# A change to a kernel

A Trainium2 kernel in raw Bass. Each change is traced through the code before it is run; then its result is given, and at the end why.

## The inputs

From the reference program:

~~~python
D_MODEL = 1024
BATCH = 1
SEQ = 512
DEPTH = 1
DEC_BATCH = 8
DEC_SEQ = 16
PAST_LEN = 256
CHUNK = 64
EPS = 1e-6
ROPE_BASE = 10000.0
RET_HEADS = 8
RET_DK = 64
RET_DV = 64
MLA_HEADS = 8
MLA_NOPE = 64
MLA_ROPE = 32
MLA_V = 64
MLA_Q_RANK = 256
MLA_KV_RANK = 256
Q_BLOCK = 128
RET_QK_W = RET_HEADS * RET_DK
RET_V_W = RET_HEADS * RET_DV
MLA_OUT_W = MLA_HEADS * MLA_V
MIX_W = RET_V_W + MLA_OUT_W
IN_COLS = 2 * RET_QK_W + 2 * RET_V_W + MLA_Q_RANK + MLA_KV_RANK + MLA_ROPE
PEER_HEADS = 8
PEER_N_KEYS = 128
PEER_N_EXPERTS = PEER_N_KEYS * PEER_N_KEYS
PEER_DK = 256
PEER_TOPK = 16
PEER_BLOCK = 256
kernel_name = 'hybrid_retention_mla_peer_stream'
_drawn_inputs = setup_inputs
def setup_inputs(seed: int = 0) -> dict:
    key = jax.random.key(seed)
    ks = jax.random.split(key, 20)
    f32 = jnp.float32
    def nrm(k, shape, scale):
        return jax.random.normal(k, shape, f32) * scale
    def gain(k, shape):
        return 1.0 + 0.02 * jax.random.normal(k, shape, f32)
    return {
        'x_prompt': nrm(ks[0], (BATCH, SEQ, D_MODEL), 1.0),
        'x_sample': nrm(ks[1], (DEC_BATCH, DEC_SEQ, D_MODEL), 1.0),
        'cache_mla_ckv': nrm(ks[2], (DEPTH, DEC_BATCH, PAST_LEN, MLA_KV_RANK), 1.0),
        'cache_mla_krope': nrm(ks[3], (DEPTH, DEC_BATCH, PAST_LEN, MLA_ROPE), 1.0),
        'state_retention': nrm(ks[4], (DEPTH, DEC_BATCH, RET_HEADS, RET_DK, RET_DV), 0.5),
        'ln1_w': gain(ks[5], (DEPTH, D_MODEL)),
        'w_in': nrm(ks[6], (DEPTH, D_MODEL, IN_COLS), D_MODEL ** -0.5),
        'ret_gn_w': gain(ks[7], (DEPTH, RET_V_W)),
        'mla_q_norm_w': gain(ks[8], (DEPTH, MLA_Q_RANK)),
        'mla_w_uq': nrm(ks[9], (DEPTH, MLA_Q_RANK, MLA_HEADS, MLA_NOPE + MLA_ROPE), MLA_Q_RANK ** -0.5),
        'mla_kv_norm_w': gain(ks[10], (DEPTH, MLA_KV_RANK)),
        'mla_w_uk': nrm(ks[11], (DEPTH, MLA_KV_RANK, MLA_HEADS, MLA_NOPE), MLA_KV_RANK ** -0.5),
        'mla_w_uv': nrm(ks[12], (DEPTH, MLA_KV_RANK, MLA_HEADS, MLA_V), MLA_KV_RANK ** -0.5),
        'w_o': nrm(ks[13], (DEPTH, MIX_W, D_MODEL), MIX_W ** -0.5),
        'ln2_w': gain(ks[14], (DEPTH, D_MODEL)),
        'peer_w_q': nrm(ks[15], (DEPTH, D_MODEL, PEER_HEADS * PEER_DK), D_MODEL ** -0.5),
        'peer_sub_keys': nrm(ks[16], (DEPTH, PEER_HEADS, 2, PEER_N_KEYS, PEER_DK // 2), (PEER_DK // 2) ** -0.5),
        'peer_u': nrm(ks[17], (DEPTH, PEER_N_EXPERTS, D_MODEL), D_MODEL ** -0.5),
        'peer_v': nrm(ks[18], (DEPTH, PEER_N_EXPERTS, D_MODEL), PEER_HEADS ** -0.5),
        'lnf_w': gain(ks[19], (D_MODEL,)),
    }
def setup_inputs(seed=0):
    import zlib
    import numpy as np
    out = dict(_drawn_inputs(seed))
    spreads = {}
    factors = {'ret_gn_w': 13.089,
     'mla_q_norm_w': 7.588,
     'mla_kv_norm_w': 2.736,
     'lnf_w': 22.76,
     'ln2_w': 13.378}
    for name, (base, spread) in spreads.items():
        noise = np.random.default_rng([zlib.crc32(name.encode()), seed]).standard_normal(out[name].shape)
        drawn = base * np.exp(spread * noise) if base else spread * noise
        out[name] = jnp.asarray(drawn.astype(out[name].dtype))
    for name, factor in factors.items():
        out[name] = (out[name] * factor).astype(out[name].dtype)
    return out
~~~

## The kernel

This version passes the check below. Parts that the changes do not touch are left out, as marked.

~~~python
from contextlib import ExitStack
import numpy as np
import concourse.bass as bass
from concourse import mybir
F32 = mybir.dt.float32
U32 = mybir.dt.uint32
ALU = mybir.AluOpType
ACT = mybir.ActivationFunctionType
AX_X = mybir.AxisListType.X
P = 128
D_MODEL = 1024
SEQ = 512
DEC_BATCH = 8
DEC_SEQ = 16
PAST = 256
CHUNK = 64
EPS = 1e-6
HEADS = 8
HD = 64
# ... lines 20 to 23 left out
PROMPT_TILES = SEQ // P
TILES = PROMPT_TILES + 1
SAMPLE = PROMPT_TILES
KD = D_MODEL // P
KEYS = 128
TOPK = 16
EXPERTS = KEYS * KEYS
HP = 2 * HEADS
PICKS = HEADS * TOPK
SLOTS = 8
ROUNDS = PICKS // SLOTS
GROUP = 2
GROUPS = SLOTS // GROUP
SCALE = float(QD) ** -0.5
OFF_Q, OFF_K, OFF_V, OFF_G = 0, 512, 1024, 1536
# ... lines 39 to 64 stand in the diff
    return range(before, before + slot_units(t)[step])
def log_decay():
    return np.log1p(-np.exp2(-5.0 - np.arange(HEADS)))
def tables():
    pos = np.concatenate([np.arange(SEQ), PAST + np.tile(np.arange(DEC_SEQ), DEC_BATCH)]).astype(np.float32)
# ... lines 70 to 84 left out
    own = (i[:, None] // DEC_SEQ == np.arange(DEC_BATCH)[None, :]).astype(np.float64)
    q_prompt = np.exp(lg[None, :] * (i[:, None] + 1.0))
    q_sample = np.exp(lg[None, :] * (s[:, None] + 1.0))[:, :, None] * own[:, None, :]
# ... lines 88 to 91 left out
    out = dict(cos64=cos64, sin64=sin64, cos32=cos32, sin32=sin32, d_prompt=d_prompt, d_sample=d_sample,
               q_prompt=q_prompt, q_sample=q_sample, k_prompt=k_prompt, k_sample=k_sample, own=own,
               s_decay=np.tile(np.exp(lg * P)[None, :], (HD, 1)), ident=np.eye(P),
               count16=np.tile(np.arange(TOPK)[None, :], (P, 1)))
    return {k: np.ascontiguousarray(v.astype(np.float32)) for k, v in out.items()}
def build(nc, a, out):
    g_sample = [float(np.exp(v * DEC_SEQ)) for v in log_decay()]
    ctx = ExitStack()
    with ctx:
        def sb(name, shape, dt=F32):
            return ctx.enter_context(nc.sbuf_tensor(name, shape, dt))
        def sem(name):
            return ctx.enter_context(nc.semaphore(name))
# ... lines 105 to 108 left out
        PJ, MIX, R = 0, 3104, 4128
# ... lines 110 to 120 left out
        q_sample = sb("q_sample", [P, HEADS, DEC_BATCH])
        k_prompt = sb("k_prompt", [P, HEADS])
        k_sample = sb("k_sample", [P, HEADS])
        own = sb("own", [P, DEC_BATCH])
        s_decay = sb("s_decay", [HD, HEADS])
        count16 = sb("count16", [P, TOPK])
        ident = sb("ident", [P, P])
        ln1 = sb("ln1", [P, KD])
# ... lines 129 to 137 left out
        st_in = [keys_all[0:HD, 512 * i:512 * i + 512].rearrange("p (b e) -> p b e", b=DEC_BATCH) for i in range(2)]
        st_out = [keys_all[0:HD, 1024 + 512 * i:1536 + 512 * i].rearrange("p (b e) -> p b e", b=DEC_BATCH)
                  for i in range(2)]
        state = sb("state", [HD, HEADS, HD])
        hbuf = sb("hbuf", [P, 2, D_MODEL])
        xn2 = sb("xn2", [P, 2, D_MODEL])
        eidx = sb("eidx", [P, 2, PICKS], U32)
        gate = sb("gate", [P, 2, PICKS])
# ... lines 146 to 151 left out
        ssq1 = sb("ssq1", [P, TILES])
        rstd1 = sb("rstd1", [P, TILES])
        stat = sb("stat", [P, 64])
        def wv(lo, n, parts=P, dt=None):
            return work[0:parts, lo:lo + n]
        def three(ap, k):
            return ap.rearrange("p (k n) -> p k n", k=k)
        flat_rows = rows[:, :, :].rearrange("p s n -> p (s n)")
        xt = three(flat_rows[:, 0:TILES * D_MODEL], KD)
        win = [three(flat_rows[:, 5120 + 4096 * i:9216 + 4096 * i], KD) for i in range(2)]
        stage = three(flat_rows[:, 13312:13312 + 4 * 512], 4)
        xs = three(wv(R, TILES * D_MODEL), TILES)
        sq_junk = wv(R + TILES * D_MODEL, D_MODEL)
# ... lines 165 to 168 left out
        q_t = three(wv(R + 2048, 1024, HD), HEADS)
        k_t = three(wv(R + 3072, 1024, HD), HEADS)
        s_td = [three(wv(R + 4096 + 512 * i, 512), 4) for i in range(2)]
        kdec = wv(R + 5120, 512)
        ret_o = wv(R + 5632, 512)
        osq = wv(R + 6144, 512)
        vmask = [three(wv(R + 6656 + 512 * i, 512), DEC_BATCH) for i in range(2)]
        ost = [three(wv(R + 7680, 512), DEC_BATCH)] * 2
# ... lines 177 to 193 left out
        mix_t = three(wv(R + 1728, 1024), KD)
        ca_t = [three(wv(PJ + 1536 * i, 512), 2) for i in range(2)]
        ca = [three(wv(PJ + 1536 * i + 512, 512), 2) for i in range(2)]
        ca_r = [wv(PJ + 1536 * i + 1024, 256, ROPE) for i in range(2)]
        ca_n = [wv(PJ + 1536 * i + 1280, 256, DEC_SEQ) for i in range(2)]
# ... lines 199 to 213 stand in the diff
        def f4(i, parts=P):
            return F[i][0:parts, :].rearrange("p (k n) -> p k n", k=4)
        def f8(i, parts=P):
            return F[i][0:parts, :].rearrange("p (k n) -> p k n", k=8)
        xt_in, xs_in, consts_in, small_in = (sem("xt0_in"), sem("xt_in")), sem("xs_in"), sem("consts_in"), sem("small_in")
        win_in = [sem(f"win_in{i}") for i in range(2)]
        stored = [sem(f"stored{i}") for i in range(4)]
        pj_in, xres_in, wblk_in = sem("pj_in"), sem("xres_in"), [sem(f"wblk_in{i}") for i in range(WB)]
        dmask_in = sem("dmask_in")
        st_landed = [sem(f"st_landed{i}") for i in range(2)]
        st_stored = [sem(f"st_stored{i}") for i in range(2)]
        keys_in = [sem(f"keys_in{i}") for i in range(2)]
        values_in = [sem(f"values_in{i}") for i in range(2)]
        outs_done = sem("outs_done")
        new_ckv_out = sem("new_ckv_out")
        y_out = sem("y_out")
        sq_done, ms1, root1, rstd1_ok = sem("sq_done"), sem("ms1"), sem("root1"), sem("rstd1_ok")
        xt_ok, mm_in, ev_in = sem("xt_ok"), sem("mm_in"), sem("ev_in")
        dve_step, act_step = sem("dve_step"), sem("act_step")
        qk_ok, tr_qk, ev_qk = sem("qk_ok"), sem("tr_qk"), sem("ev_qk")
        mm_s, ev_s, mm_oi, mm_os, mm_up = sem("mm_s"), sem("ev_s"), sem("mm_oi"), sem("mm_os"), sem("mm_up")
        mm_ss, ev_ss, mm_su, ev_su, vm_ok = sem("mm_ss"), sem("ev_ss"), sem("mm_su"), sem("ev_su"), sem("vm_ok")
        kd_ok, state_ok = sem("kd_ok"), sem("state_ok")
        ms_gn, root_gn, eg_ok = sem("ms_gn"), sem("root_gn"), sem("eg_ok")
        y_ok = sem("y_ok")
        ms_c, root_c, c_ok, kpe_ok = sem("ms_c"), sem("root_c"), sem("c_ok"), sem("kpe_ok")
        tr_c, ev_c, mm_pe, qpe_ok = sem("tr_c"), sem("ev_c"), sem("mm_pe"), sem("qpe_ok")
        mm_qn, ev_qn, tr_pe, ev_pe, mm_ql, ev_ql = (sem("mm_qn"), sem("ev_qn"), sem("tr_pe"), sem("ev_pe"),
                                                    sem("mm_ql"), sem("ev_ql"))
        mm_sc, nm_ok, exp_ok, p_ok = sem("mm_sc"), sem("nm_ok"), sem("exp_ok"), sem("p_ok")
        tr_p, ev_pt, mm_pv, ev_pv = sem("tr_p"), sem("ev_pt"), sem("mm_pv"), sem("ev_pv")
        mm_mo, ev_mo, tr_mix, ev_mix, mm_wo, h_ok = (sem("mm_mo"), sem("ev_mo"), sem("tr_mix"), sem("ev_mix"),
                                                     sem("mm_wo"), sem("h_ok"))
        wblk_used = sem("wblk_used")
        ms_2, root_2, x2_ok, tr_x2, ev_x2 = sem("ms_2"), sem("root_2"), sem("x2_ok"), sem("tr_x2"), sem("ev_x2")
        ev_pq, mm_ps, ev_ps = sem("ev_pq"), sem("mm_ps"), sem("ev_ps")
        bd_ok, be_ok, picks_ok = sem("bd_ok"), sem("be_ok"), sem("picks_ok")
        idx_here, rows_free = sem("idx_here"), sem("rows_free")
        rows_in = [sem(f"rows_in{i}") for i in range(SLOTS)]
        xps_ok, dot_ok, gel_ok, wgt_ok, diag_ok = (sem("xps_ok"), sem("dot_ok"), sem("gel_ok"), sem("wgt_ok"),
                                                   sem("diag_ok"))
# ... lines 255 to 269 stand in the diff
        def pieces(t):
            return [(P * j, min(P, nkeys(t) - P * j)) for j in range((nkeys(t) + P - 1) // P)]
        block = ctx.enter_context(nc.Block())
        @block.sync
# ... lines 274 to 280 stand in the diff
            for dst, name in ((q_prompt, "q_prompt"), (k_prompt, "k_prompt"), (k_sample, "k_sample"), (own, "own"),
                              (s_decay, "s_decay"), (count16, "count16"), (ident, "ident"), (gnw, "gn"),
                              (qnw, "qn"), (kvw, "kvn"), (ln2, "ln2"), (lnf, "lnf")):
                sp.dma_start(dst[:, :], a[name]).then_inc(consts_in, 16)
            sp.dma_start(xt[:, :, P:], a["x_t"][:, :, P:]).then_inc(xt_in[1], 16)
            sp.dma_start(w_uq[:, :, :], a["w_uq"].rearrange("(k p) n -> p k n", p=P)).then_inc(small_in, 16)
            sp.dma_start(w_ukt[:, :, :], a["w_ukt"]).then_inc(small_in, 16)
            sp.dma_start(w_uv[:, :, :], a["w_uv"].rearrange("(k p) n -> p k n", p=P)).then_inc(small_in, 16)
            sp.dma_start(subk[:, :, :], a["subk"]).then_inc(small_in, 16)
# ... lines 290 to 357 left out
            sp.wait_ge(y_out, 16 * TILES)
            sp.wait_ge(outs_done, 16 * (1 + SAMPLE + TILES))
            for i in range(2):
                sp.wait_ge(st_stored[i], 16 * HEADS // 2)
        @block.gpsimd
        def _(pool):
            for n in range(12):
                cb = n % 6
                if n >= 2:
                    pool.wait_ge(mm_in, n - 1 if n <= 7 else 6 + SAMPLE * (n - 7))
                pool.dma_start(win[n % 2][:, :, 0:width[cb]],
                               a["w_in"][:, 512 * cb:512 * cb + width[cb]].rearrange("(k p) n -> p k n", p=P)
                               ).then_inc(win_in[n % 2], 16)
            pool.wait_ge(mm_in, NIN)
# ... lines 372 to 379 stand in the diff
                        pool.nop(nofuse=True)
                        nc.gpsimd.tensor_copy(cur[:, half, :], eidx[:, t % 2, bass.ds(r2 * (2 * SLOTS) + half * SLOTS, SLOTS)]
                                              ).then_inc(idx_here, 1)
                        pool.wait_ge(idx_here, j + 1)
                        for s in range(SLOTS):
                            pool.wait_ge(rows_free, j * SLOTS + s + 1)
                            pool.nop(nofuse=True)
                            nc.gpsimd.indirect_dma_start(
                                rows[:, s, :], None, a["uv"], bass.IndirectOffsetOnAxis(cur[:, half, s:s + 1], 0)
                            ).then_inc(rows_in[s], 16)
# ... lines 390 to 409 stand in the diff
                pe.wait_ge(qk_ok, t + 1)
                for g in range(4):
# ... lines 412 to 415 left out
            def ret_scores(t):
# ... lines 417 to 422 left out
            def ret_sums(t):
# ... lines 424 to 431 left out
                if t < SAMPLE:
                    if t >= 1:
                        pe.wait_ge(state_ok, t)
                        for h in range(HEADS):
                            last = mm(f8(3)[:, h, :], q_t[:, h, :], state[:, h, :], start=True, stop=True)
                        last.then_inc(mm_os, 1)
                    for h in range(HEADS):
# ... lines 439 to 456 stand in the diff
                pe.wait_ge(c_ok, t + 1)
                pe.wait_ge(kpe_ok, t + 1)
# ... lines 459 to 461 left out
                tr(F[3][0:ROPE, 0:P], kpe, ident[:, :]).then_inc(tr_c, 1)
            def q_rope(t):
# ... lines 464 to 467 left out
            def q_nope(t):
# ... lines 469 to 474 left out
            def q_lat(t, k):
# ... lines 476 to 492 left out
            def scores(t, u):
# ... lines 494 to 504 left out
                else:
                    pe.wait_ge(keys_in[u % 2], 32 * (u // 2 + 1))
                    cut = slice(DEC_SEQ * u, DEC_SEQ * u + DEC_SEQ)
# ... lines 508 to 538 left out
            def values_up(t):
# ... lines 540 to 545 left out
            def turn_mix(t):
# ... lines 547 to 554 left out
            def w_o(t, i):
# ... lines 556 to 564 left out
            def turn_x2(t):
# ... lines 566 to 571 left out
            def query(t, i):
# ... lines 573 to 601 left out
            def add_pick(j, s):
                pe.wait_ge(diag_ok, j * SLOTS + s + 1)
# ... lines 604 to 608 left out
            def unit(number):
# ... lines 610 to 612 left out
                for i in range(GROUP):
                    pick = number * GROUP + i
# ... lines 615 to 634 stand in the diff
                        q_rope(t)
                    elif step == "q_nope":
                        q_nope(t)
                    elif step == "q_lat":
# ... lines 639 to 663 left out
            with pe.Fori(0, ROUNDS) as r:
                for s in range(SLOTS):
                    add_pick(r + SAMPLE * ROUNDS, s)
# ... lines 667 to 680 stand in the diff
                act.wait_ge(mm_in, n + 1)
                if n >= 10:
                    act.wait_ge(stored[n % 4], 16 * ((n - 6) // 4))
                dst = pj[:, 512 * cb:512 * cb + width[cb]] if t == 0 else stage[:, n % 4, 0:width[cb]]
                nc.scalar.activation(dst, banks[n % 4][:, 0:width[cb]], ACT.Copy, scale=rstd1[:, t:t + 1]
                                     ).then_inc(ev_in, 1)
                if t >= 1:
                    act.wait_ge(ev_in, n + 1)
# ... lines 689 to 694 stand in the diff
                    dst = (q_t, q_t, k_t, k_t)[g][:, 4 * (g % 2):4 * (g % 2) + 4, :]
                    copy(dst, f4(g, HD)).then_inc(ev_qk, 1)
                nc.scalar.activation(sgm, pj[:, OFF_G:OFF_G + 512], ACT.Exp, scale=-1.0).then_inc(eg_ok, 1)
# ... lines 698 to 702 left out
            def turn_c(t):
# ... lines 704 to 707 left out
                copy(rt, F[3][0:ROPE, 0:P]).then_inc(ev_c, 1)
            def q_nope(t):
# ... lines 710 to 712 left out
            def q_lat(t, k):
# ... lines 714 to 721 left out
            def exps(t, u):
# ... lines 723 to 727 left out
                nc.scalar.activation(prob[u % 2][:, 0:nk], F[u % 2][:, 0:nk], ACT.Exp, scale=SCALE,
                                     bias=stat[:, 24 + u % 2:25 + u % 2],
                                     accum_out=stat[:, 26 + u % 2:27 + u % 2]).then_inc(exp_ok, 1)
# ... lines 731 to 750 left out
            def values_up(t):
                act.wait_ge(mm_mo, t + 1)
                copy(mix[:, 512:1024], F[0][:, :]).then_inc(ev_mo, 1)
            def turn_mix(t):
# ... lines 755 to 757 left out
            def turn_x2(t):
# ... lines 759 to 761 left out
            def copy_queries(t, g):
                act.wait_ge(wblk_used, t * (KD + HP) + KD + 4 * g + 4)
                copy(pq_t[:, 4 * g:4 * g + 4, :], f4(3 if g % 2 == 0 else 0)).then_inc(ev_pq, 1)
# ... lines 765 to 776 stand in the diff
                                         ).then_inc(wgt_ok, 1)
                for i in range(GROUP):
                    s = GROUP * g + i
                    act.wait_ge(wgt_ok, j * SLOTS + s + 1)
                    act.wait_ge(rows_free, j * SLOTS + s + 1 + SLOTS - DR)
                    nc.scalar.activation(diag[:, s % DR, :], ident[:, :], ACT.Copy, scale=wgt[:, s:s + 1]
                                         ).then_inc(diag_ok, 1)
            def finish(t):
                act.wait_ge(rows_free, SLOTS + PICKS * (t + 1))
                act.wait_ge(dot_ok, GROUPS * ROUNDS * (t + 1))
                nc.scalar.activation(xps[:, :], acc[:, :], ACT.Square, accum_out=stat[:, 36:37]).then_inc(sq_f, 1)
                act.wait_ge(ms_f, t + 1)
                nc.scalar.activation(stat[:, 38:39], stat[:, 37:38], ACT.Sqrt).then_inc(root_f, 1)
# ... lines 790 to 807 stand in the diff
                        act.wait_ge(ms_gn, t + 1)
                        nc.scalar.activation(stat[:, 8:16], stat[:, 0:8], ACT.Sqrt).then_inc(root_gn, 1)
                    elif step == "latents":
                        act.wait_ge(ms_c, t + 1)
                        nc.scalar.activation(stat[:, 18:20], stat[:, 16:18], ACT.Sqrt).then_inc(root_c, 1)
# ... lines 813 to 829 left out
                    elif step == "norm2":
                        act.wait_ge(ms_2, t + 1)
                        nc.scalar.activation(stat[:, 31:32], stat[:, 30:31], ACT.Sqrt).then_inc(root_2, 1)
                    elif step == "turn_x2":
                        turn_x2(t)
                    elif step == "query":
                        if i % 2 == 1 and i < HEADS:
# ... lines 837 to 851 stand in the diff
        def _(dve):
            v = nc.vector
            steps = [0]
            def link(ins):
                steps[0] += 1
                ins.then_inc(dve_step, 1)
                dve.wait_ge(dve_step, steps[0])
            def row(ap, n):
                return ap.unsqueeze(2).to_broadcast([ap.shape[0], ap.shape[1], n])
            def mid(ap, n):
                return ap.unsqueeze(1).to_broadcast([ap.shape[0], n, ap.shape[1]])
            def rotate(dst, src, tmp, cos, sin, heads, half):
# ... lines 864 to 866 left out
                c, sn = mid(cos, heads), mid(sin, heads)
                v.tensor_tensor(d[:, :, 0, :], s[:, :, 0, :], c, ALU.mult)
                v.tensor_tensor(m[:, :, 0, :], s[:, :, 1, :], sn, ALU.mult)
                v.tensor_tensor(d[:, :, 1, :], s[:, :, 1, :], c, ALU.mult)
# ... lines 871 to 892 stand in the diff
                dve.wait_ge(qk_ok, t + 1)
                kd = k_sample if t == SAMPLE else k_prompt
                v.tensor_tensor(three(kdec, HEADS), three(qk[:, 512:1024], HEADS), row(kd[:, :], HD), ALU.mult
                                ).then_inc(kd_ok, 1)
            def ret_scores(t):
                if t == SAMPLE:
                    dve.wait_ge(dmask_in, 16)
# ... lines 900 to 922 stand in the diff
                    link(v.tensor_tensor(ret_o, ret_o, F[2][:, :], ALU.add))
                else:
                    if t == 0:
                        link(v.tensor_copy(ret_o, F[2][:, :]))
# ... lines 927 to 931 left out
                    if t == 0:
                        v.tensor_copy(state[:, :, :], f8(0, HD)).then_inc(state_ok, 1)
                    else:
                        link(v.tensor_tensor(state[:, :, :], state[:, :, :], row(s_decay[:, :], HD), ALU.mult))
                        v.tensor_tensor(state[:, :, :], state[:, :, :], f8(0, HD), ALU.add).then_inc(state_ok, 1)
# ... lines 937 to 943 left out
            def silu(t):
# ... lines 945 to 953 left out
            def stats(t):
# ... lines 955 to 962 left out
            def latents(t):
# ... lines 964 to 990 left out
            def residual(t):
# ... lines 992 to 999 left out
            def norm2(t):
                dve.wait_ge(root_2, t + 1)
                link(v.reciprocal(stat[:, 31:32], stat[:, 31:32]))
                v.scalar_tensor_tensor(xn2[:, t % 2, :], hbuf[:, t % 2, :], stat[:, 31:32], ln2[:, :],
                                       ALU.mult, ALU.mult).then_inc(x2_ok, 1)
            def top16(span, values_of, vals, idx):
                for i in span:
                    last = v.max(vals[:, i, 0:8], values_of(i))
                link(last)
                for i in span:
                    v.max_index(idx[:, i, 0:8], vals[:, i, 0:8], values_of(i))
                for i in span:
                    last = v.match_replace(values_of(i), vals[:, i, 0:8], values_of(i), LOWEST)
                link(last)
                for i in span:
                    last = v.max(vals[:, i, 8:16], values_of(i))
                link(last)
                for i in span:
# ... lines 1018 to 1050 stand in the diff
                else:
                    dve.wait_ge(ev_in, NIN)
                v.tensor_copy(xps[:, :], xn2[:, t % 2, :]).then_inc(xps_ok, 1)
# ... lines 1054 to 1060 left out
            def finish(t):
# ... lines 1062 to 1066 left out
                v.scalar_tensor_tensor(hbuf[:, t % 2, :], acc[:, :], stat[:, 39:40], lnf[:, :],
                                       ALU.mult, ALU.mult).then_inc(y_done, 1)
# ... lines 1069 to 1077 left out
            def run_units(t, step):
                if t >= 1 and len(unit_span(t, step)):
                    span = unit_span(t, step)
                    lead = DVE_LEAD if span.start > 0 else 0
# ... lines 1082 to 1094 stand in the diff
                        silu(t)
                    elif step == "stats":
                        stats(t)
                    elif step == "latents":
# ... lines 1099 to 1107 left out
                            maxima(t, i - 1)
                    elif step == "residual":
# ... lines 1110 to 1128 stand in the diff
            finish(SAMPLE - 1)
            first_dot(SAMPLE)
            with dve.Fori(0, ROUNDS) as r:
                for s in range(SLOTS):
                    dot(r + SAMPLE * ROUNDS, s)
            finish(SAMPLE)
def kernel(**inputs):
# ... lines 1136 to 1142 left out
    x_all = np.concatenate([x["x_prompt"][0], x["x_sample"].reshape(P, D_MODEL)], axis=0)
    cache = x["cache_mla_ckv"][0]
    arrays.update(
        x_all=x_all,
        x_t=con(x_all.T.reshape(KD, P, TILES * P).transpose(1, 0, 2)),
        ln1=con(x["ln1_w"][0].reshape(KD, P).T),
# ... lines 1149 to 1154 left out
        w_o=con(x["w_o"][0]),
# ... lines 1156 to 1161 left out
        state=con(x["state_retention"][0]),
# ... lines 1163 to 1167 left out
    ins = {k: nc.dram_tensor(f"in_{k}", v.shape, F32, kind="ExternalInput").ap() for k, v in arrays.items()}
# ... lines 1169 to 1180 left out
~~~

## The check

Each version is built for the chip and then run in the instruction-level simulator with its race detector on. The run must end, and the outputs must be finite and agree with the reference within bounds. A version can fail by a data race, a semaphore race, a deadlock, NaN or inf, wrong values, a read of memory that it has not written, or a refusal by the build. The simulator fills memory that was never written with NaN and refuses most reads of bytes that still belong to an earlier tile.

## Change 1, to the kernel above

~~~diff
--- before.py
+++ after.py
@@ -39,26 +39,33 @@
 OFF_CQ, OFF_CKV, OFF_KPE = 2048, 2304, 2560
 MASKED = -1e30
 LOWEST = -3.0e38
-STEPS = ([("rotate", 0, 1), ("turn_qk", 0, 1), ("ret_scores", 0, 1), ("ret_sums", 0, 2), ("ret_norm", 0, 1),
-          ("silu", 0, 1), ("stats", 0, 1), ("latents", 0, 1), ("turn_c", 0, 2), ("q_rope", 0, 1),
-          ("q_nope", 0, 1), ("q_lat", 0, 1), ("q_lat", 1, 1)]
-         + [("attend", i, 1 + (i % 3 != 2)) for i in range(HEADS + 3)]
-         + [("values_up", 0, 2), ("turn_mix", 0, 1)]
-         + [("w_o", i, 1) for i in range(4)]
-         + [("residual", 0, 1), ("norm2", 0, 1), ("turn_x2", 0, 2)]
-         + [("query", i, 1) for i in range(HEADS + 2)]
-         + [("pairs", 0, 1)] + [("best", i, 1) for i in range(4)]
-         + [("places", 0, 1), ("picks", 0, 1), ("picks", 1, 1), ("gates", 0, 1)])
+PARTS = 2
+PART_PICKS = PICKS // PARTS
+def steps_of(t):
+    attend = (1.2, 1.4, 1.8, 2.3, 1.6)[t]
+    states = [("state", i, 0.8) for i in range(HEADS)] if t == SAMPLE else []
+    return ([("rotate", 0, 1.3), ("turn_qk", 0, 1.6), ("ret_scores", 0, 0.9), ("ret_sums", 0, 1.2)] + states
+            + [("ret_norm", 0, 1.4), ("silu", 0, 1.2), ("stats", 0, 0.5), ("latents", 0, 0.6), ("turn_c", 0, 0.6),
+               ("q_rope", 0, 0.5), ("q_nope", 0, 1.5), ("q_lat", 0, 1.5), ("q_lat", 1, 0.8)]
+            + [("attend", i, attend) for i in range(HEADS + 3)]
+            + [("values_up", 0, 0.9), ("turn_mix", 0, 0.9)]
+            + [("w_o", i, 1.5) for i in range(4)]
+            + [("residual", 0, 1.0), ("norm2", 0, 0.5), ("turn_x2", 0, 0.9)]
+            + [("query", i, 1.5) for i in range(HEADS + 1)]
+            + [("keys", 2, 1.3), ("keys", 3, 1.3), ("pairs", 1, 0.4), ("best", 2, 1.1), ("best", 3, 1.1), ("places", 1, 0.3),
+               ("picks", 1, 2.0), ("gates", 1, 0.2)])
 UNITS = PICKS // GROUP
-RESERVE = 6
+RESERVE = 5
 DVE_LEAD = 1
-assert sum(n for _, _, n in STEPS) == UNITS
 def slot_units(t):
-    counts, skip = [], RESERVE if t == 1 else 0
-    for _, _, n in STEPS:
-        cut = min(skip, n)
+    shares = [share for _, _, share in steps_of(t)]
+    counts, before, skip = [], 0, RESERVE if t == 1 else 0
+    for i in range(len(shares)):
+        upto = round(UNITS * sum(shares[:i + 1]) / sum(shares))
+        cut = min(skip, upto - before)
         skip -= cut
-        counts.append(n - cut)
+        counts.append(upto - before - cut)
+        before = upto
     return counts
 def unit_span(t, step):
     before = (UNITS * (t - 1) - RESERVE if t >= 2 else 0) + sum(slot_units(t)[:step])
@@ -199,15 +206,16 @@
         x2_t = three(wv(R, 1024), KD)
         pq_t = three(wv(R + 1024, 2048), HP)
         sc = three(wv(R + 3072, 2048), HP)
-        cand = wv(R + 5120, 2048).rearrange("p (h i j) -> p h i j", h=HEADS, i=TOPK)
-        candf = three(wv(R + 5120, 2048), HEADS)
-        hot = wv(R + 7168, 2048).rearrange("p (h k i) -> p h k i", h=HEADS, k=TOPK)
+        PART = HEADS // PARTS
+        cand = wv(R + 5120, 1024).rearrange("p (h i j) -> p h i j", h=PART, i=TOPK)
+        candf = three(wv(R + 5120, 1024), PART)
+        hot = wv(R + 7168, 1024).rearrange("p (h k i) -> p h k i", h=PART, k=TOPK)
         tv = three(wv(MIX, 256), HP)
         ti = three(wv(MIX + 256, 256).bitcast(U32), HP)
         tif = three(wv(MIX + 512, 256), HP)
         bv = three(wv(MIX + 768, 128), HEADS)
         bj = three(wv(MIX + 896, 128).bitcast(U32), HEADS)
-        sm = [wv(R + 128 * i, 128) for i in range(8)]
+        sm = [wv(R + 6144 + PART_PICKS * i, PART_PICKS) for i in range(8)]
         F = [ctx.enter_context(nc.psum_tensor(f"F{i}", [P, 512], F32)) for i in range(4)]
         acc = ctx.enter_context(nc.psum_tensor("acc", [P, D_MODEL], F32))
         xps = ctx.enter_context(nc.psum_tensor("xps", [P, D_MODEL], F32))
@@ -255,15 +263,13 @@
         sq_f, ms_f, root_f, y_done = sem("sq_f"), sem("ms_f"), sem("root_f"), sem("y_done")
         items = [(cb, 0) for cb in range(6)] + [(cb, t) for cb in range(6) for t in range(1, TILES)]
         NIN = len(items)
-        beside = [units for _, _, units in STEPS]
-        for step in range(len(STEPS)):
-            beside[step] = min(beside[step], NIN - 6 - sum(beside[:step]))
+        last_beside = [name for name, i, _ in steps_of(0)].index("query") + HEADS - 1
+        halves = 2 * (NIN - 6)
         def beside_first(step):
-            before = 6 + sum(beside[:step])
-            return range(before, before + beside[step])
+            at = [halves * min(k, last_beside + 1) // (last_beside + 1) for k in (step, step + 1)]
+            return [(6 + m // 2, m % 2) for m in range(at[0], at[1])]
         banks = [acc[:, 0:512], acc[:, 512:1024], xps[:, 0:512], xps[:, 512:1024]]
         width = [512] * 5 + [ROPE]
-        N_SMALL = 7
         stores = [16 * len(range(6 + (i - 6) % 4, NIN, 4)) for i in range(4)]
         def nkeys(t):
             return P * (t + 1) if t < SAMPLE else PAST + DEC_SEQ
@@ -274,7 +280,10 @@
         def _(sp):
             sp.dma_start(xt[:, :, 0:P], a["x_t"][:, :, 0:P]).then_inc(xt_in[0], 16)
             sp.dma_start(ln1[:, :], a["ln1"]).then_inc(xt_in[0], 16)
-            sp.dma_start(xs, a["x_all"].rearrange("(t p) d -> p t d", p=P)).then_inc(xs_in, 16)
+            for t in range(TILES):
+                sp.dma_start(xs[:, t, :], a["x_all"][P * t:P * t + P, :]).then_inc(xs_in, 16)
+                if t == 0:
+                    sp.wait_ge(win_in[1], 16 * 2)
             for dst, name in ((cos64, "cos64"), (sin64, "sin64"), (cos32, "cos32"), (sin32, "sin32"),
                               (q_sample, "q_sample"), (dmask, "d_prompt")):
                 sp.dma_start(dst[:, :, :], a[name]).then_inc(consts_in, 16)
@@ -372,8 +381,9 @@
             for i in range(4):
                 pool.wait_ge(stored[i], stores[i])
             for t in range(TILES):
-                pool.wait_ge(picks_ok, t + 1)
-                with pool.Fori(0, ROUNDS // 2) as r2:
+              for part in range(PARTS):
+                pool.wait_ge(picks_ok, PARTS * t + part + 1)
+                with pool.Fori(part * ROUNDS // 2 // PARTS, (part + 1) * ROUNDS // 2 // PARTS) as r2:
                     for half in range(2):
                         j = r2 * 2 + (t * ROUNDS + half)
                         pool.wait_ge(rows_free, j * SLOTS + 1)
@@ -390,20 +400,23 @@
         @block.tensor
         def _(pe):
             mm, tr = nc.tensor.matmul, nc.tensor.transpose
-            def project_in(n):
+            def project_in(n, half):
                 cb, t = items[n]
                 load = cb if n < 6 else 6 + cb
-                if t <= 1:
+                if t <= 1 and half == 0:
                     pe.wait_ge(win_in[load % 2], 16 * (load // 2 + 1))
-                pe.wait_ge(xt_ok, KD if t == 0 else 2 * KD)
-                if n >= 4:
+                if half == 0:
+                    pe.wait_ge(xt_ok, KD if t == 0 else 2 * KD)
+                if n >= 4 and half == 0:
                     pe.wait_ge(ev_in, n - 3)
-                for k in range(KD):
+                for k in range(KD // 2 * half, KD // 2 * half + KD // 2):
                     last = mm(banks[n % 4][:, 0:width[cb]], xt[:, k, P * t:P * t + P],
                               win[load % 2][:, k, 0:width[cb]], start=(k == 0), stop=(k == KD - 1))
-                last.then_inc(mm_in, 1)
+                if half == 1:
+                    last.then_inc(mm_in, 1)
             for n in range(6):
-                project_in(n)
+                for half in range(2):
+                    project_in(n, half)
             pe.wait_ge(consts_in, 16 * 18)
             pe.wait_ge(small_in, 16 * 4)
             def turn_qk(t):
@@ -439,18 +452,17 @@
                         last = mm(f8(0, HD)[:, h, :], kdec[:, HD * h:HD * h + HD], v[:, HD * h:HD * h + HD],
                                   start=True, stop=True)
                     last.then_inc(mm_up, 1)
-                else:
-                    for h in range(HEADS):
-                        if h >= 2:
-                            pe.wait_ge(ev_ss, h - 1)
-                        pe.wait_ge(st_landed[h % 2], 16 * (h // 2 + 1))
-                        mm(F[h % 2][:, :], q_t[:, h, :], st_in[h % 2].rearrange("p b e -> p (b e)"),
-                           start=True, stop=True).then_inc(mm_ss, 1)
-                        if h >= 1:
-                            pe.wait_ge(ev_su, h)
-                        pe.wait_ge(vm_ok, h + 1)
-                        mm(F[3][0:HD, :], kdec[:, HD * h:HD * h + HD], vmask[h % 2].rearrange("p b e -> p (b e)"),
-                           start=True, stop=True).then_inc(mm_su, 1)
+            def sample_state(h):
+                if h >= 2:
+                    pe.wait_ge(ev_ss, h - 1)
+                pe.wait_ge(st_landed[h % 2], 16 * (h // 2 + 1))
+                mm(F[h % 2][:, :], q_t[:, h, :], st_in[h % 2].rearrange("p b e -> p (b e)"),
+                   start=True, stop=True).then_inc(mm_ss, 1)
+                if h >= 1:
+                    pe.wait_ge(ev_su, h)
+                pe.wait_ge(vm_ok, h + 1)
+                mm(F[3][0:HD, :], kdec[:, HD * h:HD * h + HD], vmask[h % 2].rearrange("p b e -> p (b e)"),
+                   start=True, stop=True).then_inc(mm_su, 1)
             w4 = w_uq[:, :, :].rearrange("p k (h d) -> p k h d", h=HEADS)
             def turn_c(t):
                 kv_new = ckv[:, t, :] if t < SAMPLE else ckvn_s
@@ -615,20 +627,22 @@
                     add_pick(pick // SLOTS, pick % SLOTS)
             def run_units(t, step):
                 if t == 0:
-                    for n in beside_first(step):
-                        project_in(n)
+                    for n, half in beside_first(step):
+                        project_in(n, half)
                 else:
                     for number in unit_span(t, step):
                         unit(number)
             pe.sem_inc(rows_free, SLOTS)
             for t in range(TILES):
-                for number, (step, i, _) in enumerate(STEPS):
+                for number, (step, i, _) in enumerate(steps_of(t)):
                     if step == "turn_qk":
                         turn_qk(t)
                     elif step == "ret_scores":
                         ret_scores(t)
                     elif step == "ret_sums":
                         ret_sums(t)
+                    elif step == "state":
+                        sample_state(i)
                     elif step == "turn_c":
                         turn_c(t)
                     elif step == "q_rope":
@@ -667,14 +681,16 @@
         @block.scalar
         def _(act):
             copy = nc.scalar.copy
-            act.wait_ge(xs_in, 16)
-            for t in range(TILES):
-                if t >= 1:
-                    act.wait_ge(sq_done, t)
-                nc.scalar.activation(sq_junk, xs[:, t, :], ACT.Square, accum_out=ssq1[:, t:t + 1]
-                                     ).then_inc(sq_done, 1)
-            act.wait_ge(ms1, 1)
-            nc.scalar.activation(rstd1[:, :], ssq1[:, :], ACT.Sqrt).then_inc(root1, 1)
+            def token_roots(first, last):
+                act.wait_ge(xs_in, 16 * last)
+                for t in range(first, last):
+                    if t >= 1:
+                        act.wait_ge(sq_done, t)
+                    nc.scalar.activation(sq_junk, xs[:, t, :], ACT.Square, accum_out=ssq1[:, t:t + 1]
+                                         ).then_inc(sq_done, 1)
+                act.wait_ge(ms1, 1 + (first > 0))
+                nc.scalar.activation(rstd1[:, first:last], ssq1[:, first:last], ACT.Sqrt).then_inc(root1, 1)
+            token_roots(0, 1)
             act.wait_ge(rstd1_ok, 1)
             def project_in(n):
                 cb, t = items[n]
@@ -689,6 +705,9 @@
                     act.dma_start(proj_d[t, :, 512 * cb:512 * cb + width[cb]], dst).then_inc(stored[n % 4], 16)
             for n in range(6):
                 project_in(n)
+                if n == 3:
+                    token_roots(1, TILES)
+            act.wait_ge(rstd1_ok, 2)
             def turn_qk(t):
                 for g in range(4):
                     act.wait_ge(tr_qk, 4 * t + g + 1)
@@ -765,12 +784,15 @@
             def copy_key_scores(t, g):
                 act.wait_ge(mm_ps, 4 * t + g + 1)
                 copy(sc[:, 4 * g:4 * g + 4, :], f4(1 + g % 2)).then_inc(ev_ps, 1)
-            def weights(t, j, g, gate_at):
+            def exp_gates(t, part):
+                act.wait_ge(bd_ok, PARTS * t + part + 1)
+                nc.scalar.activation(sm[1], sm[0], ACT.Exp).then_inc(be_ok, 1)
+            def weights(t, part, j, g, gate_at):
                 act.wait_ge(dot_ok, j * GROUPS + g + 1)
                 cols = slice(GROUP * g, GROUP * g + GROUP)
                 nc.scalar.activation(gel[:, cols], dots[:, cols], ACT.Gelu).then_inc(gel_ok, 1)
                 act.wait_ge(gel_ok, j * GROUPS + g + 1)
-                act.wait_ge(picks_ok, t + 1)
+                act.wait_ge(picks_ok, PARTS * t + part + 1)
                 for i in range(GROUP):
                     s = GROUP * g + i
                     nc.scalar.activation(wgt[:, s:s + 1], gel[:, s:s + 1], ACT.Copy, scale=gate_at(s)
@@ -790,18 +812,19 @@
             def unit(number):
                 e, n = divmod(number, UNITS)
                 r, g = divmod(n, GROUPS)
-                weights(e, e * ROUNDS + r, g, lambda s: gate[:, e % 2, r * SLOTS + s:r * SLOTS + s + 1])
+                weights(e, r * PARTS // ROUNDS, e * ROUNDS + r, g, lambda s: gate[:, e % 2, r * SLOTS + s:r * SLOTS + s + 1])
                 if n == UNITS - 1:
                     finish(e)
             def run_units(t, step):
                 if t == 0:
-                    for n in beside_first(step):
-                        project_in(n)
+                    for n, half in beside_first(step):
+                        if half == 1:
+                            project_in(n)
                 else:
                     for number in unit_span(t, step):
                         unit(number)
             for t in range(TILES):
-                for number, (step, i, _) in enumerate(STEPS):
+                for number, (step, i, _) in enumerate(steps_of(t)):
                     if step == "turn_qk":
                         turn_qk(t)
                     elif step == "silu":
@@ -837,15 +860,16 @@
                             copy_queries(t, i // 2)
                         if i >= 2 and i % 2 == 0:
                             copy_key_scores(t, i // 2 - 1)
-                    elif step == "picks" and i == 0:
-                        act.wait_ge(bd_ok, t + 1)
-                        nc.scalar.activation(sm[1], sm[0], ACT.Exp).then_inc(be_ok, 1)
+                        if i == 8:
+                            exp_gates(t, 0)
+                    elif step == "picks":
+                        exp_gates(t, i)
                     run_units(t, number)
             for number in range(UNITS * SAMPLE - RESERVE, UNITS * SAMPLE):
                 unit(number)
             with act.Fori(0, ROUNDS) as r:
                 for g in range(GROUPS):
-                    weights(SAMPLE, r + SAMPLE * ROUNDS, g,
+                    weights(SAMPLE, PARTS - 1, r + SAMPLE * ROUNDS, g,
                             lambda s: gate[:, SAMPLE % 2, bass.ds(r * SLOTS + s, 1)])
             finish(SAMPLE)
         @block.vector
@@ -871,22 +895,23 @@
                 link(v.tensor_tensor(m[:, :, 1, :], s[:, :, 0, :], sn, ALU.mult))
                 v.tensor_tensor(d[:, :, 0, :], d[:, :, 0, :], m[:, :, 0, :], ALU.subtract)
                 return v.tensor_tensor(d[:, :, 1, :], d[:, :, 1, :], m[:, :, 1, :], ALU.add)
-            for part, (lo, hi) in enumerate(((0, P), (P, TILES * P))):
+            for part, (first, last) in enumerate(((0, 1), (1, TILES))):
                 dve.wait_ge(xt_in[part], 16 * (2 - part))
                 for k in range(KD):
-                    v.tensor_scalar(xt[:, k, lo:hi], xt[:, k, lo:hi], ln1[:, k:k + 1], None, ALU.mult
-                                    ).then_inc(xt_ok, 1)
-            dve.wait_ge(sq_done, TILES)
-            v.tensor_scalar(ssq1[:, :], ssq1[:, :], 1.0 / D_MODEL, EPS, ALU.mult, ALU.add).then_inc(ms1, 1)
-            dve.wait_ge(root1, 1)
-            v.reciprocal(rstd1[:, :], rstd1[:, :]).then_inc(rstd1_ok, 1)
+                    v.tensor_scalar(xt[:, k, P * first:P * last], xt[:, k, P * first:P * last], ln1[:, k:k + 1], None,
+                                    ALU.mult).then_inc(xt_ok, 1)
+                dve.wait_ge(sq_done, last)
+                v.tensor_scalar(ssq1[:, first:last], ssq1[:, first:last], 1.0 / D_MODEL, EPS, ALU.mult, ALU.add
+                                ).then_inc(ms1, 1)
+                dve.wait_ge(root1, part + 1)
+                v.reciprocal(rstd1[:, first:last], rstd1[:, first:last]).then_inc(rstd1_ok, 1)
             dve.wait_ge(consts_in, 16 * 18)
             o3 = three(ret_o, HEADS)
             def rotate_qk(t):
                 if t == 0:
                     dve.wait_ge(ev_in, 6)
                 else:
-                    dve.wait_ge(picks_ok, t)
+                    dve.wait_ge(picks_ok, PARTS * t)
                     dve.wait_ge(pj_in, 16 * t)
                 rotate(qk, pj[:, 0:1024], rtmp, cos64[:, t, :], sin64[:, t, :], 2 * HEADS, HD // 2
                        ).then_inc(qk_ok, 1)
@@ -900,23 +925,22 @@
                 for g in range(2):
                     dve.wait_ge(mm_s, 2 * t + g + 1)
                     v.tensor_tensor(s_td[g], f4(g), dmask[:, 4 * g:4 * g + 4, :], ALU.mult).then_inc(ev_s, 1)
-            def sample_states(t):
+            def sample_state(h):
                 vv = three(pj[:, OFF_V:OFF_V + 512], HEADS)
-                for h in range(HEADS):
-                    if h >= 2:
-                        dve.wait_ge(mm_su, h - 1)
-                    v.tensor_tensor(vmask[h % 2], mid(vv[:, h, :], DEC_BATCH), row(own[:, :], HD), ALU.mult
-                                    ).then_inc(vm_ok, 1)
-                    dve.wait_ge(mm_ss, h + 1)
-                    v.tensor_tensor(ost[0], f8(h % 2), row(q_sample[:, h, :], HD), ALU.mult).then_inc(ev_ss, 1)
-                    dve.wait_ge(ev_ss, h + 1)
-                    link(v.tensor_reduce(o3[:, h, :], ost[0].rearrange("p b e -> p e b"), AX_X, ALU.add))
-                    dve.wait_ge(mm_su, h + 1)
-                    if h >= 2:
-                        dve.wait_ge(st_stored[h % 2], 16 * (h // 2))
-                    v.scalar_tensor_tensor(st_out[h % 2].rearrange("p b e -> p (b e)"),
-                                           st_in[h % 2].rearrange("p b e -> p (b e)"), g_sample[h],
-                                           F[3][0:HD, :], ALU.mult, ALU.add).then_inc(ev_su, 1)
+                if h >= 2:
+                    dve.wait_ge(mm_su, h - 1)
+                v.tensor_tensor(vmask[h % 2], mid(vv[:, h, :], DEC_BATCH), row(own[:, :], HD), ALU.mult
+                                ).then_inc(vm_ok, 1)
+                dve.wait_ge(mm_ss, h + 1)
+                v.tensor_tensor(ost[0], f8(h % 2), row(q_sample[:, h, :], HD), ALU.mult).then_inc(ev_ss, 1)
+                dve.wait_ge(ev_ss, h + 1)
+                link(v.tensor_reduce(o3[:, h, :], ost[0].rearrange("p b e -> p e b"), AX_X, ALU.add))
+                dve.wait_ge(mm_su, h + 1)
+                if h >= 2:
+                    dve.wait_ge(st_stored[h % 2], 16 * (h // 2))
+                v.scalar_tensor_tensor(st_out[h % 2].rearrange("p b e -> p (b e)"),
+                                       st_in[h % 2].rearrange("p b e -> p (b e)"), g_sample[h],
+                                       F[3][0:HD, :], ALU.mult, ALU.add).then_inc(ev_su, 1)
             def ret_norm(t):
                 dve.wait_ge(mm_oi, t + 1)
                 if t == SAMPLE:
@@ -1018,33 +1042,42 @@
                     last = v.max_index(idx[:, i, 8:16], vals[:, i, 8:16], values_of(i))
                 link(last)
             tv4 = tv.rearrange("p (h c) k -> p h c k", c=2)
+            ti4 = ti.rearrange("p (h c) k -> p h c k", c=2)
             tif4 = tif.rearrange("p (h c) k -> p h c k", c=2)
             hot3 = hot.rearrange("p h k i -> p (h k) i")
-            wide = [P, HEADS, TOPK, TOPK]
-            def pairs():
-                v.tensor_copy(tif, ti)
-                link(v.tensor_tensor(cand, tv4[:, :, 0, :].unsqueeze(3).to_broadcast(wide),
-                                     tv4[:, :, 1, :].unsqueeze(2).to_broadcast(wide), ALU.add))
-            def places(t):
-                v.tensor_tensor(three(sm[0], HEADS), bv, bv[:, :, 0:1].to_broadcast([P, HEADS, TOPK]),
+            wide = [P, PART, TOPK, TOPK]
+            def pairs(part):
+                heads = slice(PART * part, PART * part + PART)
+                v.tensor_copy(tif4[:, heads], ti4[:, heads])
+                link(v.tensor_tensor(cand, tv4[:, heads, 0, :].unsqueeze(3).to_broadcast(wide),
+                                     tv4[:, heads, 1, :].unsqueeze(2).to_broadcast(wide), ALU.add))
+            def places(t, part):
+                heads = slice(PART * part, PART * part + PART)
+                v.tensor_tensor(three(sm[0], PART), bv[:, heads], bv[:, heads, 0:1].to_broadcast([P, PART, TOPK]),
                                 ALU.subtract).then_inc(bd_ok, 1)
-                v.tensor_scalar(sm[2].bitcast(U32), bj.rearrange("p h k -> p (h k)"), 4, None,
-                                ALU.logical_shift_right)
-                link(v.tensor_scalar(sm[3].bitcast(U32), bj.rearrange("p h k -> p (h k)"), TOPK - 1, None,
-                                     ALU.bitwise_and))
+                place = bj[:, heads].rearrange("p h k -> p (h k)")
+                v.tensor_scalar(sm[2].bitcast(U32), place, 4, None, ALU.logical_shift_right)
+                link(v.tensor_scalar(sm[3].bitcast(U32), place, TOPK - 1, None, ALU.bitwise_and))
                 v.tensor_copy(sm[4], sm[2].bitcast(U32))
                 link(v.tensor_copy(sm[5], sm[3].bitcast(U32)))
-            def look_up(c):
-                link(v.tensor_tensor(hot3, row(sm[4 + c], TOPK), mid(count16[:, :], PICKS), ALU.is_equal))
-                link(v.tensor_tensor(hot, hot, tif4[:, :, c, :].unsqueeze(2).to_broadcast(wide), ALU.mult))
+            def look_up(part, c):
+                heads = slice(PART * part, PART * part + PART)
+                link(v.tensor_tensor(hot3, row(sm[4 + c], TOPK), mid(count16[:, :], PART_PICKS), ALU.is_equal))
+                link(v.tensor_tensor(hot, hot, tif4[:, heads, c, :].unsqueeze(2).to_broadcast(wide), ALU.mult))
                 link(v.tensor_reduce(sm[6 + c], hot3, AX_X, ALU.add))
-            def gates(t):
-                v.scalar_tensor_tensor(eidx[:, t % 2, :], sm[6], float(KEYS), sm[7], ALU.mult, ALU.add)
-                dve.wait_ge(be_ok, t + 1)
-                link(v.tensor_reduce(stat[:, 48:56], three(sm[1], HEADS), AX_X, ALU.add))
-                link(v.reciprocal(stat[:, 48:56], stat[:, 48:56]))
-                v.tensor_tensor(three(gate[:, t % 2, :], HEADS), three(sm[1], HEADS), row(stat[:, 48:56], TOPK),
+            def gates(t, part):
+                cols = slice(PART_PICKS * part, PART_PICKS * part + PART_PICKS)
+                v.scalar_tensor_tensor(eidx[:, t % 2, cols], sm[6], float(KEYS), sm[7], ALU.mult, ALU.add)
+                dve.wait_ge(be_ok, PARTS * t + part + 1)
+                link(v.tensor_reduce(stat[:, 48:48 + PART], three(sm[1], PART), AX_X, ALU.add))
+                link(v.reciprocal(stat[:, 48:48 + PART], stat[:, 48:48 + PART]))
+                v.tensor_tensor(three(gate[:, t % 2, cols], PART), three(sm[1], PART), row(stat[:, 48:48 + PART], TOPK),
                                 ALU.mult).then_inc(picks_ok, 1)
+            def key_top16(t, g):
+                dve.wait_ge(ev_ps, 4 * t + g + 1)
+                top16(range(4 * g, 4 * g + 4), lambda i: sc[:, i, :], tv, ti)
+            def best(i):
+                top16(range(2 * i, 2 * i + 2), lambda i: candf[:, i % PART, :], bv, bj)
             def first_dot(t):
                 if t >= 1:
                     dve.wait_ge(sq_f, t)
@@ -1082,13 +1115,13 @@
                     for number in range(span.start + lead, span.stop + DVE_LEAD):
                         unit(number)
             for t in range(TILES):
-                for number, (step, i, _) in enumerate(STEPS):
+                for number, (step, i, _) in enumerate(steps_of(t)):
                     if step == "rotate":
                         rotate_qk(t)
                     elif step == "ret_scores":
                         ret_scores(t)
-                    elif step == "ret_sums" and t == SAMPLE:
-                        sample_states(t)
+                    elif step == "state":
+                        sample_state(i)
                     elif step == "ret_norm":
                         ret_norm(t)
                     elif step == "silu":
@@ -1110,19 +1143,32 @@
                         residual(t)
                     elif step == "norm2":
                         norm2(t)
-                    elif step == "query" and i >= 3 and i % 2 == 1:
-                        dve.wait_ge(ev_ps, 4 * t + i // 2)
-                        top16(range(4 * (i // 2 - 1), 4 * (i // 2)), lambda i: sc[:, i, :], tv, ti)
+                    elif step == "query":
+                        if i == 3 or i == 5:
+                            key_top16(t, (i - 3) // 2)
+                        elif i == 6:
+                            pairs(0)
+                            best(0)
+                        elif i == 7:
+                            best(1)
+                            places(t, 0)
+                        elif i == 8:
+                            for c in range(2):
+                                look_up(0, c)
+                            gates(t, 0)
+                    elif step == "keys":
+                        key_top16(t, i)
                     elif step == "pairs":
-                        pairs()
+                        pairs(i)
                     elif step == "best":
-                        top16(range(2 * i, 2 * i + 2), lambda i: candf[:, i, :], bv, bj)
+                        best(i)
                     elif step == "places":
-                        places(t)
+                        places(t, i)
                     elif step == "picks":
-                        look_up(i)
+                        for c in range(2):
+                            look_up(i, c)
                     elif step == "gates":
-                        gates(t)
+                        gates(t, i)
                     run_units(t, number)
             for number in range(UNITS * SAMPLE - RESERVE + DVE_LEAD, UNITS * SAMPLE):
                 unit(number)
~~~

### Trace

1. Hunks in order.
 - `STEPS` becomes `steps_of(t)`, and `slot_units` splits 64 units by shares; `RESERVE` is 5.
 - `cand`, `hot` and `sm` are halved and moved within `work`.
 - `beside_first` yields half projections.
 - `xs` arrives by five DMAs on `xs_in`, with a `win_in[1]` wait after the first.
 - The Pool gathers in two parts on `picks_ok`.
 - PE `project_in` takes a half, and `sample_state(h)` becomes a step (F0, F1, F3).
 - ACT gets `token_roots` in two calls, `exp_gates`, and `weights` with a part.
 - DVE gets the norm in two parts, split `pairs`/`places`/`look_up`/`gates`, and new dispatch.

2. Unit counts. `upto` ends at round(64*sum/sum) = 64. At t=1, 5 units are cut, leaving 59: numbers 0..58. At t=2, `before` = 64-5 = 59, so the span runs 59..122. At t=4 it ends at 250, and the tails run 251..255. DVE runs to 251 with its lead, and its tail starts at 252. PE, ACT and DVE agree on the numbers.

3. Half projections. `NIN` = 6+24 = 30, so `halves` = 48. The index pair m=0,1 gives (6,0),(6,1); m=47 gives (29,1). Step `last_beside` is query 7 and ends at 48. PE increments `mm_in` only at half 1, and ACT calls `project_in(n)` only at half 1. A bank stays open across a step, but it lies in `acc`/`xps`, while step work uses F. `ev_in >= n-3` is waited before half 0 clears the bank. For t=0 in `n < 6`, half 0 waits `win_in` and half 1 follows on the same queue. This agrees.

4. Work regions. `sc` is R+3072..5120, `cand` 5120..6144, `sm` 6144..6656 (8*64), `hot` 7168..8192. They are disjoint from each other and from `x2_t`, `pq_t` and `sc`, so part 0 may run while PE still reads queries. The lines between 177 and 193 are left out; the older, larger `cand`/`hot` already spanned all these bytes, though later in the tile.

5. Part 0 data. `key_top16` at query 3 and 5 covers hp 0..7, that is heads 0..3. `pairs(0)` reads heads 0..3, and `best(0)`, `best(1)` cover `candf` 0..3. `keys` 2 and 3 fill hp 8..15 before `pairs(1)`; `best(2)`, `best(3)` use `candf[i % 4]`. ACT copies key scores at i = 2, 4, 6, 8, so `ev_ps` 4t+4 comes at i=8, before `keys` 3. PE's `query` body is left out. Nothing depended on a DVE or ACT action at i=9 except the top-16 that moved.

6. Can part 1 overwrite `sm[0]` or `sm[1]` too early? `gates(t,0)` waits `be_ok >= 2t+1`, so ACT has read `sm[0]` before `places(t,1)` writes it. ACT rewrites `sm[1]` only after `bd_ok >= 2t+2`, an increment by a later DVE instruction than the gate multiply, and the VectorE queue is strict FIFO. No overlap remains. The order ACT i=8, DVE i=8 has no cycle: `places(t,0)` is at i=7.

7. `picks_ok`: two increments a tile. Pool waits 2t+1 and 2t+2, with Fori bounds 0..4 and 4..8; r2=3, half=1 reads picks 56..63, and r2=4 starts at 64. `weights` waits 2e+part+1 with part = r*2//16, which is 0 for r=7 and 1 for r=8. `rotate_qk` waits 2t. The last loop waits 10, the total. Writes of `eidx` columns 64..127 do not touch what the Pool reads in part 0.

8. `sample_state`: h=0 needs `st_landed[0]` 16 and `vm_ok` 1; h=1 needs `ev_su` 1; h=7 needs `ev_ss` 6, `ev_su` 7, `vm_ok` 8. DVE writes `vmask` first, then waits `mm_ss` and `mm_su`, which PE issues in the same step. The units in between need only PE, ACT and DVE steps already reached, and the Pool's gathers. No cycle is visible.

9. Start-up, for deadlock. SP waits `win_in[1] >= 32`, met by loads n=1 and n=3. Load 3 waits `mm_in >= 2`; PE items 0 and 1 need `xt_ok >= 8`, from `xt_in[0]`, issued earlier. So SP proceeds. ACT does `token_roots(0,1)`, then n=0..3, then `token_roots(1,5)`; `ms1 >= 2` needs DVE part 1, hence `xt_in[1]`, which SP issues later without needing ACT. PE n=4 needs `ev_in` 1. No cycle.

10. Start-up, for the count on `xs_in`. ACT first waits `act.wait_ge(xs_in, 16 * last)` with last=1, so 16, then reads `xs[:, 0, :]`. Before the change one DMA fed the semaphore; now five do. Can the DMA for t=1 be in flight while that for t=0 is not complete? SP issues t=0, waits `win_in[1] >= 32`, then issues t=1..4.

11. What that wait proves: `win_in[1]` 32 follows load 3, which follows `mm_in` 2, which follows PE items 0 and 1. Those need `win_in[0]`, `win_in[1]`, and `xt_ok` 8. For `n < 4` PE takes no `ev_in` wait, so ACT's evacuation, `rstd1_ok`, `sq_done` and `xs_in` are nowhere in the chain. DVE's eight `xt_ok` increments precede its `sq_done` wait. SP may therefore issue t=1 while t=0 is in flight and ACT still waits.

12. Does the queue order close it? The Trainium skill's DMA page says completion is not FIFO per issuing engine, and that when two in-flight DMAs share a semaphore, early engine completions of the later can fill the count of the earlier. So 16 may be 15 from t=0 and one from t=1, or any mix, and the `Square` read of `xs[:, 0, :]` is not ordered after its own load. The second wait, at 80, is the total and sound. Usual timing favours the first transfer, since load 3 comes much later, but no line orders it.

13. Other shared semaphores: `consts_in` (18), `small_in` (4) and `xt_in[0]` (2) are waited at totals. `win_in` load n=5 waits `mm_in` 4, after PE has passed the n=3 wait, so SP's 32 has only two possible sources.

14. Weighing. Counts, parts, regions and step order hold. The one open place is `xs_in >= 16`, which increments of later `xs` DMAs can help to meet. A detector that judges ordering would report it as a semaphore race at the start; values would likely be right on the simulated schedule. The forecast is a semaphore race, with a pass possible if the detector takes the single issuing queue as ordered.

Verdict before the run: it fails with a semaphore race (chance of passing: 36 in 100).

### Result

The version failed with a semaphore race.

~~~text
SemaphoreRace: SP (I-56) increments semaphore 102:xs_in from 16 to 32 and is not ordered after Activation (I-6282)'s wait for it >= 16, which can be met by SP (I-54) (incremented it to 16) and also by this update: on hardware the wait may pass after either.
~~~

## Trying a fix

Steps 10 to 12 found it: SP I-54 loads tile 0 and I-56 tile 1, and `act.wait_ge(xs_in, 16 * last)` in I-6282 asks for 16. A repair must order the 16-to-32 increment after the first 16; SP, already pausing there, can wait for them.

~~~diff
--- before.py
+++ after.py
@@ -285,4 +285,5 @@
                 if t == 0:
                     sp.wait_ge(win_in[1], 16 * 2)
+                    sp.wait_ge(xs_in, 16)
             for dst, name in ((cos64, "cos64"), (sin64, "sin64"), (cos32, "cos32"), (sin32, "sin32"),
                               (q_sample, "q_sample"), (dmask, "d_prompt")):
~~~

With only the tile 0 load issued, SP's new wait can be met by that load alone. The later four increments then follow the counted ones, so ACT's wait for 16 is safe, and its wait for 80 is the total. The added wait needs no engine, only a load already issued, so it adds no cycle. What remains is a second fault behind the first, most likely in the moved `work` regions or the left-out query code. Chance of passing: 75 in 100.

The patched version passed the check.

The run confirms that SP's wait on `xs_in` orders the later four increments after the counted one; the patched version was not run on a chip. This cures the fault and keeps the five loads. It gives up letting the tile 0 load overlap SP's later transfers, which a semaphore of its own would allow; that would be a repair too, so the try's "must" is too strict. The forecast's doubt about the query code rests on left-out lines, and no run tested the other hunks alone.

## Why change 1 failed

The deciding rule: where DMAs raise a semaphore, a wait for a count below the total is safe only if each increment that it does not count is ordered after that wait, or after the increments that it counted. The Trainium skill's DMA page gives the hardware ground: two DMAs in flight on one semaphore can fill each other's count.

Before the change one DMA filled `xs`, so 16 was the semaphore's total and no later increment existed.

A chip could read stale `xs[:, 0, :]` and spoil the first tile's `rstd1`, though the late second copy probably makes it rare (not run).

The trace in hindsight. The trace's forecast named the fault that the run reported, and steps 10 to 12 decided it.

One detail of step 1 is false: `cand` and `hot` are halved but keep their starts, R+5120 and R+7168, and only `sm` is moved. Recounted: 64 units a tile, 59 at t=1, tails 251 to 255 (from 252 on DVE); 30 items and 48 halves; `picks_ok` 10; `consts_in` 18; final `xs_in` 80.

Step 4 leaned partly on left-out work slices and step 5 on PE's left-out `query` body. The result settles step 14's doubt whether the detector takes one issuing queue as ordered: for these two increments of `xs_in` it does not. The patched version keeps the split picks, half projections and state steps and passes, so the check finds no fault in them together.

To carry over. When one DMA is split into several on the same semaphore, check each wait below the total: every later increment must be ordered after that wait, or after the increments that it counts, which another wait for the same count can prove, as PE's `win_in` waits do here; otherwise add such a wait before the later transfers, or give the early piece its own semaphore.
